# A change to a kernel

A Trainium2 kernel in raw Bass. Each change is traced through the code before it is run; then its result is given, and at the end why.

## The inputs

From the reference program:

~~~python
D_MODEL = 1024
BATCH = 1
SEQ = 2048
DEPTH = 1
DEC_BATCH = 8
DEC_SEQ = 4
PAST_LEN = 16384
PAGE_SIZE = 128
HG_WIDTH = D_MODEL // 2
HG_DK = 128
HG_DV = 128
HG_HEADS = HG_WIDTH // HG_DK
HG_CHUNK = 64
CM_WIDTH = D_MODEL - HG_WIDTH
CM_GROUPS = 4
CM_GROUP_DIM = CM_WIDTH // CM_GROUPS
CM_CHUNK = 128
IN_WIDTH = 4 * HG_WIDTH + 2 * CM_WIDTH
N_MEM = 256
X_HEADS = 4
X_HEAD_DIM = D_MODEL // X_HEADS
D_FF = 4 * D_MODEL
EPS = 1e-6
kernel_name = "hybrid_hgrn2_gmlp_memxattn_step"
_drawn_inputs = setup_inputs
def setup_inputs(seed: int = 0) -> dict:
    key = jax.random.key(seed)
    ks = jax.random.split(key, 32)
    def nrm(k, shape, scale):
        return jax.random.normal(k, shape, jnp.float32) * scale
    def gain(k, shape):
        return 1.0 + 0.02 * jax.random.normal(k, shape, jnp.float32)
    return {
        "x_prompt": nrm(ks[0], (BATCH, SEQ, D_MODEL), 1.0),
        "x_sample": nrm(ks[1], (DEC_BATCH, DEC_SEQ, D_MODEL), 1.0),
        "mem_prompt": nrm(ks[2], (BATCH, N_MEM, D_MODEL), 1.0),
        "state_hgrn": nrm(ks[3], (DEPTH, DEC_BATCH, HG_HEADS, HG_DK, HG_DV), 0.3),
        "cache_mem_k": nrm(ks[4], (DEPTH, DEC_BATCH, N_MEM, X_HEADS, X_HEAD_DIM), 1.0),
        "cache_mem_v": nrm(ks[5], (DEPTH, DEC_BATCH, N_MEM, X_HEADS, X_HEAD_DIM), 1.0),
        "lb_param": nrm(ks[6], (DEPTH + 1, HG_WIDTH), 0.5),
        "g_mix": gain(ks[7], (DEPTH, D_MODEL)),
        "w_in": nrm(ks[8], (DEPTH, D_MODEL, IN_WIDTH), D_MODEL ** -0.5),
        "hg_norm_g": gain(ks[9], (DEPTH, HG_WIDTH)),
        "ln_v_g": gain(ks[10], (DEPTH, CM_WIDTH)),
        "ln_v_b": nrm(ks[11], (DEPTH, CM_WIDTH), 0.02),
        "w_s": nrm(ks[12], (DEPTH, CM_GROUPS, CM_CHUNK, CM_CHUNK), CM_CHUNK ** -0.5),
        "b_s": gain(ks[13], (DEPTH, CM_GROUPS, CM_CHUNK)),
        "w_out": nrm(ks[14], (DEPTH, D_MODEL, D_MODEL), D_MODEL ** -0.5),
        "g_cross": gain(ks[15], (DEPTH, D_MODEL)),
        "g_mem": gain(ks[16], (DEPTH, D_MODEL)),
        "w_cq": nrm(ks[17], (DEPTH, D_MODEL, D_MODEL), D_MODEL ** -0.5),
        "w_ck": nrm(ks[18], (DEPTH, D_MODEL, D_MODEL), D_MODEL ** -0.5),
        "w_cv": nrm(ks[19], (DEPTH, D_MODEL, D_MODEL), D_MODEL ** -0.5),
        "w_co": nrm(ks[20], (DEPTH, D_MODEL, D_MODEL), D_MODEL ** -0.5),
        "g_mlp": gain(ks[21], (DEPTH, D_MODEL)),
        "w_up": nrm(ks[22], (DEPTH, D_MODEL, D_FF), D_MODEL ** -0.5),
        "w_down": nrm(ks[23], (DEPTH, D_FF, D_MODEL), D_FF ** -0.5),
        "g_final": gain(ks[24], (D_MODEL,)),
    }
def setup_inputs(seed=0):
    import zlib
    import numpy as np
    out = dict(_drawn_inputs(seed))
    spreads = {}
    factors = {'hg_norm_g': 8.0,
     'ln_v_g': 7.622,
     'ln_v_b': 7.611,
     'b_s': 6.128,
     'g_cross': 8.0,
     'g_mem': 2.848,
     'g_mlp': 3.258,
     'g_final': 8.174}
    for name, (base, spread) in spreads.items():
        noise = np.random.default_rng([zlib.crc32(name.encode()), seed]).standard_normal(out[name].shape)
        drawn = base * np.exp(spread * noise) if base else spread * noise
        out[name] = __import__('jax').numpy.asarray(drawn.astype(out[name].dtype))
    for name, factor in factors.items():
        out[name] = (out[name] * factor).astype(out[name].dtype)
    return out
~~~

## The kernel

This version passes the check below. Parts that the changes do not touch are left out, as marked.

~~~python
import concourse.bass as bass
from concourse import mybir
from contextlib import ExitStack
F32 = mybir.dt.float32
F32R = mybir.dt.float32r
ACT = mybir.ActivationFunctionType
ALU = mybir.AluOpType
AX = mybir.AxisListType
P = 128
D = 1024
KD = D // P
SEQ = 2048
# ... lines 13 to 15 left out
HG = 512
H = 4
# ... lines 18 to 21 left out
DB, DS = 8, 4
NS = DB * DS
EPS = 1e-6
# ... lines 25 to 27 left out
GROUP = 32
# ... lines 29 to 39 left out
SLV = 3
KV = 3
S_WEIGHTS = ([("zqf", "w_in", 0, 0), ("zig", "w_in", 0, D), ("zuv", "w_in", 0, 2 * D), ("wo", "w_out", 0, 0),
              ("cq", "w_cq", 0, 0), ("co", "w_co", 0, 0)]
             + [(f"up{j}", "w_up", 0, j * D) for j in range(4)] + [(f"dn{j}", "w_down", j * D, 0) for j in range(4)])
S_ORDER = [name for name, *_ in S_WEIGHTS]
# ... lines 46 to 65 left out
        self.sem, self.step, self.prime = sem, step, prime
# ... lines 67 to 76 left out
    def next(self):
        self.n += 1
        return self.n
# ... lines 80 to 92 left out
    for i, job in enumerate(mlp):
        if not last and job in (("dn", 6, 1), ("dn", 7, 1)):
# ... lines 95 to 120 left out
    def did(self, name):
        assert self.names[self.n] == name, (self.names[self.n], name)
        self.n += 1
        return self.sem
# ... lines 125 to 139 left out
def program(nc, I, O):
    jobs = Jobs()
    ctx = ExitStack()
    def sb(name, shape, dt=F32, stack=ctx):
        return stack.enter_context(nc.sbuf_tensor(name, shape, dt))
# ... lines 145 to 149 left out
    with ctx:
# ... lines 151 to 160 left out
        ident = sb("ident", [P, P])
# ... lines 162 to 164 left out
        hgg_row = sb("hgg_row", [P, HG])
# ... lines 166 to 170 left out
        gain = sb("gain", [P, D])
# ... lines 172 to 174 left out
        y0 = sb("y0", [P, 37])
        yt = sb("yt", [P, 37])
        rstd = sb("rstd", [P, 37])
# ... lines 178 to 184 stand in the diff
        a_lo = sb("a_lo", [P, KD, BT], F32R)
        with ExitStack() as z:
            sb("below_xs0", [P, 2 * D], F32, z)
            xs0 = sb("xs0", [NS, D], F32, z)
            xns0 = sb("xns0", [NS, D], F32, z)
        with ExitStack() as z:
            x = sb("x", [P, TT, D], F32, z)
        with ExitStack() as z:
# ... lines 193 to 198 left out
        with ExitStack() as z:
# ... lines 200 to 210 left out
            stats = sb("stats", [P, TT, 6], F32, z)
# ... lines 212 to 231 left out
        with ExitStack() as z:
# ... lines 233 to 237 left out
            wq = sb("wq", [P, 4, D], F32, z)
            sb("mem_nx", [P, 2, D], F32, z)
            wt_hi = [sb(f"wt_hi{i}", [P, KD, P], F32R, z) for i in range(2)]
            wt_lo = [sb(f"wt_lo{i}", [P, KD, P], F32R, z) for i in range(2)]
            mem_raw = [sb(f"mem_raw{i}", [P, 4, 512], F32, z) for i in range(2)]
            ws_raw = sb("ws_raw", [P, H, P], F32, z)
            lbp = sb("lbp", [P, 2, H], F32, z)
# ... lines 245 to 261 stand in the diff
            q_s = sb("q_s", [NS, D], F32, z)
            ca = sb("ca", [P, NM], F32, z)
            relu_s = [sb(f"relu_s{i}", [NS, 512], F32, z) for i in range(2)]
        with ExitStack() as z:
            sb("below_kts", [P, 10 * D], F32, z)
            kts = [sb(f"kts{i}", [P, KD, NM], F32, z) for i in range(2)]
        with ExitStack() as z:
# ... lines 269 to 275 stand in the diff
            below = sb("below_w_s", [P, 16936], F32, z)
            with ExitStack() as y:
                w_s = [sb(f"w_s{i}", [P, 4, D], F32, y) for i in range(2)]
# ... lines 279 to 289 stand in the diff
            with ExitStack() as y:
                sb("below_s_all", [P, 4 * D], F32, y)
                s_all = sb("s_all", [P, DB, NM], F32, y)
# ... lines 293 to 350 left out
        act_sem, dve_sem = sem("act_chain"), sem("dve_chain")
        s_consts_in, xs0_in, xs_in, gain_s_in, s0_in, vn_out, s_out_done = (
            sem(n) for n in ("s_consts_in", "xs0_in", "xs_in", "gain_s_in", "s0_in", "vn_out", "s_out_done"))
        w_s_in = [sem(f"w_s_in{i}") for i in range(2)]
        kv_in = [sem(f"kv_in{i}") for i in range(KV)]
        pe_s, act_s, dve_s = (Steps(sem(n), names) for n, names in (
            ("pe_steps", PE_STEPS), ("act_steps", ACT_STEPS), ("dve_steps", DVE_STEPS)))
        def step(name):
            steps, = (x for x in (pe_s, act_s, dve_s) if name in x.names)
            return steps.sem, steps.names.index(name) + 1
        def own_columns(m):
            return m[:, :, :, 0:DS]
        def of_request(m, k, b):
            return m[:, k].rearrange("p b s -> p (b s)")[:, b * NS:b * NS + NS]
# ... lines 365 to 367 left out
        SQ = slice(0, NS)
        def keys_part(ps, part):
            return ps[:, 2 * part:2 * part + 2, :].rearrange("p a (i m) -> p (a i) m", m=NM)
        def kv_loads(kind, r):
# ... lines 372 to 377 stand in the diff
        def done(pos, job):
            _, _, _, last, n = jobs.of[pos, job]
            if weight_tiles(job):
# ... lines 381 to 420 left out
        def feature_tiles(ps, width=P):
# ... lines 422 to 425 left out
        def _(sp):
# ... lines 427 to 477 left out
            def load_group(g):
                if g >= 3:
                    sp.wait_ge(mem_lo.sem, mem_lo.at(pos, g - 3 if g < 5 else g - 2))
                if g < 8:
                    r0, c0 = (g % 2) * 512, (g % 4 // 2) * 512
                    w = I["w_ck" if g < 4 else "w_cv"][0][r0:r0 + 512, c0:c0 + 512].rearrange("(k p) c -> p k c", p=P)
                    dst = raw_tiles(g)[:]
                else:
                    w = I["w_co"][0][(g - 8) * XD:(g - 7) * XD, :].rearrange("(k p) c -> p k c", p=P)
                    dst = raw_tiles(g)[:].rearrange("p (k a) c -> p k (a c)", k=2)
# ... lines 488 to 571 left out
            def load_product(name):
                _, w, row, col = S_WEIGHTS[S_ORDER.index(name)]
                for i in range(2):
                    sp.dma_start(w_s[i][:], I[w][0][row + 512 * i:row + 512 * i + 512, col:col + D].rearrange(
# ... lines 576 to 579 left out
                             ).then_inc(kv_in[b], 16)
            def load_gain_s(name):
                sp.dma_start(gain_s[:], I[name][0:1, :].broadcast_to([NS, D])).then_inc(gain_s_in, 16)
# ... lines 583 to 591 stand in the diff
                            sp.dma_start(w4[rows, g, :], I["w_s"][0, g, 0:DS, 0:DS].rearrange("t s -> s t")
                                         ).then_inc(s_consts_in, 16)
                        sp.dma_start(b4[rows, :], I["b_s"][0, :, 0:DS].rearrange("g t -> t g")
                                     ).then_inc(s_consts_in, 16)
                load_product("zqf")
            def sample_loads(pos, e):
                if pos == "first":
                    if e in (1, 2):
                        sp.wait_ge(*step(("zqf", "zig")[e - 1]))
                        load_product(("zig", "zuv")[e - 1])
                    if e == 3:
                        sp.wait_ge(*step("zuv"))
                        sp.dma_start(s0[:], I["state_hgrn"][0].rearrange("b h k v -> k b h v")).then_inc(s0_in, 16)
# ... lines 605 to 608 left out
                if pos == "second":
# ... lines 610 to 619 left out
                    if e == 6:
                        sp.wait_ge(*step(f"kt{DB - 1}"))
# ... lines 622 to 681 left out
        def _(pe):
# ... lines 683 to 736 left out
            def to_columns(name, ps, tiles):
                for i, t in enumerate(tiles):
                    m = nc.tensor.transpose(ps[:, i * NS:i * NS + NS], t, ident[0:NS, 0:NS])
                m.then_inc(pe_s.did(name), 1)
            def tiles_of(t, n=KD):
                return [t[:, k * P:k * P + P] for k in range(n)]
# ... lines 743 to 801 left out
            def within_chunk(pos, u):
# ... lines 803 to 807 left out
                for j in range(2):
                    keys, queries = kq[:, 0, c, 2 * p + j], kq[:, 1, c, 2 * p + j]
                    for l in range(LEVELS):
# ... lines 811 to 813 left out
                        for g in range(P // GROUP):
                            own = slice(g * GROUP, g * GROUP + GROUP)
                            if l < GROUP_LEVELS:
                                to = ps[own, 3, (2 * l + j) * GROUP:(2 * l + j + 1) * GROUP]
                                q = queries[:, own]
                                if l:
                                    to, q = (t.rearrange("p (n w) -> p n w", w=w)[:, :, w // 2:] for t in (to, q))
                            else:
# ... lines 822 to 824 left out
                                to, q = ps[own, 2, j * P + right.start:j * P + right.stop], queries[:, right]
# ... lines 826 to 935 left out
            def sample_products(pos, e, point):
# ... lines 937 to 944 left out
                def product(name, src=xt):
                    for i in range(2):
                        pe.wait_ge(w_s_in[i], 16 * (S_ORDER.index(name) + 1))
                    for k in range(KD):
                        for c in range(2):
                            rows = slice((2 * (k % 2) + c) * NS, (2 * (k % 2) + c + 1) * NS)
                            m = nc.tensor.matmul(ps[rows, 0, :], src[:, k, :], w_s[k // 4][:, k % 4, c * 512:c * 512 + 512],
                                                 start=(k < 2), stop=(k >= KD - 2))
                    m.then_inc(pe_s.did(name), 1)
                def keys_transposed(r):
                    b, n = kv_loads("k", r)
                    pe.wait_ge(kv_in[b], 16 * n)
                    for k in range(KD):
                        for t in range(MT):
                            m = nc.tensor.transpose(ps[:, k // 2, (k % 2) * NM + t * P:(k % 2) * NM + t * P + P],
# ... lines 960 to 970 stand in the diff
                        b, n = kv_loads("v", r)
                        pe.wait_ge(kv_in[b], 16 * n)
# ... lines 973 to 980 left out
                if (pos, e, point) == ("first", 1, "b"):
                    pe.wait_ge(*step("zfq"))
                    to_columns("zt", ps[:, 1, :], tiles_of(zfq[:, 0, :], H) + tiles_of(zfq[:, 1, :], H))
                if (pos, e, point) == ("first", 2, "a"):
                    product("zig")
                if (pos, e, point) == ("first", 2, "b"):
                    pe.wait_ge(*step("scaled"))
# ... lines 988 to 1010 stand in the diff
                        m = nc.tensor.matmul(ps[SQ, 1, g * P:g * P + P], ws_s[:, g].rearrange("p b t -> p (b t)"),
                                             vn_s[:, g * P:g * P + P], start=True, stop=True)
                    m.then_inc(pe_s.did("mix"), 1)
                if (pos, e, point) == ("first", 5, "a"):
                    pe.wait_ge(*step("kd_rows"))
                    pe.wait_ge(*step("vm"))
                    states(0)
                if (pos, e, point) == ("first", 5, "b"):
                    pe.wait_ge(*step("new0"))
# ... lines 1020 to 1026 stand in the diff
                if (pos, e, point) == ("second", 1, "b"):
                    pe.wait_ge(*step("xn2"))
                    to_columns("n2", ps[:, 1, :], tiles_of(xns))
# ... lines 1030 to 1032 left out
                if (pos, e, point) == ("second", 2, "b"):
                    pe.wait_ge(*step("q_rows"))
                    to_columns("qt", ps[:, 1, :], tiles_of(q_s))
                if pos == "second" and 3 <= e <= 6:
# ... lines 1037 to 1043 left out
                    if point == "c":
# ... lines 1045 to 1047 left out
                        for i in range(2):
                            for k in (0, 2, 4, 6, 1, 3, 5, 7):
                                rows = slice(k // 2 * NS, k // 2 * NS + NS)
# ... lines 1051 to 1076 left out
                if (pos, e) in ups:
# ... lines 1078 to 1081 left out
                    if point == "b":
                        pe.wait_ge(*step(f"sq{j}"))
# ... lines 1084 to 1090 left out
        def _(act):
            link = Links(act_sem)
            tables = nc.scalar.preload_act_table_set
            def rsqrt(pos, tag, n):
                tables("natural_log_exp_and_others")
                act.wait_ge(var_ready.sem, var_ready.at(pos, tag))
                c = slice(stat(tag), stat(tag) + n)
                nc.scalar.activation(lnv[:, c], var[:, c], ACT.Ln).then_inc(act_sem, 1)
                act.wait_ge(act_sem, link.next())
                nc.scalar.activation(y0[:, c], lnv[:, c], ACT.Exp, scale=-0.5).then_inc(rstd0_ready.sem, 1)
            def squares(tag, tiles, junk):
# ... lines 1102 to 1113 stand in the diff
                nc.scalar.activation(dst, src, ACT.Copy, scale=scale).then_inc(hi_ready.sem, 1)
            def n1_squares(pos, p):
                t = 2 * p
# ... lines 1117 to 1125 left out
            def split_hi(g):
# ... lines 1127 to 1129 left out
                nc.scalar.copy(ring_half(g)[:, :, 0, :], raw_tiles(g)[:]).then_inc(mem_hi.sem, 1)
            def rows_out(name, c):
# ... lines 1132 to 1134 left out
                nc.scalar.copy(kn[c][:], out_of(pos, (name, c))[:, 0:MT, :]).then_inc(evacuated_of(pos, (name, c)), 1)
# ... lines 1136 to 1184 left out
            def sample_scalar(pos, e):
                ps = half[other_half(pos, e)]
                if (pos, e) == ("first", 1):
# ... lines 1188 to 1192 left out
                    nc.scalar.activation(qq_s[:], zt[:, 1], ACT.Sigmoid).then_inc(act_s.did("sig"), 1)
                if (pos, e) == ("first", 2):
                    tables("natural_log_exp_and_others")
                    act.wait_ge(*step("sig"))
                    for h in range(H):
                        ins = nc.scalar.activation(bb_s[:, h, :], bb_s[:, h, :], ACT.Ln, scale=oml[:, h:h + 1],
                                                   bias=lb[:, h:h + 1])
                    ins.then_inc(act_s.did("logf"), 1)
                    act.wait_ge(*step("args"))
                    nc.scalar.activation(dec_s[:], dec_s[:], ACT.Abs).then_inc(act_sem, 1)
                    act.wait_ge(act_sem, link.next())
                    nc.scalar.activation(dec_s[:], dec_s[:], ACT.Exp, scale=-1.0).then_inc(act_s.did("decays"), 1)
                    tables("sigmoid_and_others")
# ... lines 1206 to 1212 stand in the diff
                    nc.scalar.activation(vn_s[:], vn_s[:], ACT.Gelu_apprx_tanh).then_inc(act_s.did("zv_gelu"), 1)
                    nc.scalar.activation(u_s[:], u_s[:], ACT.Gelu_apprx_tanh).then_inc(act_s.did("zu_gelu"), 1)
                    rsqrt_s("ln", 1, var_s, lnv_s, y0_s)
                    act.wait_ge(*step("vn"))
# ... lines 1217 to 1224 stand in the diff
                    act.wait_ge(vn_out, 16)
                if (pos, e) == ("second", 1):
                    rsqrt_s("n2", 1, var_s, lnv_s, y0_s)
                if pos == "second" and 3 <= e <= 6:
                    for i in range(2):
                        r = 2 * (e - 3) + i
                        act.wait_ge(*step(f"kt{r}"))
                        nc.scalar.copy(kts[i][:, 0:4, :], keys_part(ps, 0)).then_inc(act_s.did(f"kts{r}_0"), 1)
                    act.wait_ge(*step(f"sc{e - 3}"))
                    nc.scalar.copy(s_all[:, 2 * (e - 3):2 * (e - 3) + 2, :], ps[:, 0, :].rearrange("p (i m) -> p i m", m=NM)
                                   ).then_inc(act_s.did(f"s_rows{e - 3}"), 1)
                if (pos, e) == ("second", 7):
# ... lines 1237 to 1241 left out
                    ins.then_inc(act_s.did("p_exp"), 1)
                    act.wait_ge(*step("pt"))
                    nc.scalar.copy(p_t[:, 0:8, :], ps[:, 0:2, :].rearrange("p a (i c) -> p (a i) c", c=P)
                                   ).then_inc(act_s.did("pt_0"), 1)
                if (pos, e) == ("third", 1):
                    act.wait_ge(*step("pv0"))
                    nc.scalar.copy(ca[:], ps[:, 0, 0:XD]).then_inc(act_s.did("ca0"), 1)
# ... lines 1249 to 1254 left out
            def block_scalar(pos, b, last):
# ... lines 1256 to 1266 left out
                def unit_out(u):
# ... lines 1268 to 1278 left out
                    for j in range(2):
                        i = 2 * p + j
                        ins = nc.scalar.activation(osq[:, j, :], vv[:, c, i * P:i * P + P], ACT.Square,
                                                   accum_out=ss[:, 4 * c + i:4 * c + i + 1])
# ... lines 1283 to 1333 left out
                def exps(g, t):
                    act.wait_ge(max_ready.sem, max_ready.at(pos, g * TT + t))
                    ps = out_of(pos, ("sc", g))
                    for j in range(2):
                        h = 2 * g + j
                        ins = nc.scalar.activation(pp[:, t, h * NM:h * NM + NM], ps[:, t, j * NM:j * NM + NM], ACT.Exp,
                                                   scale=rstd[:, stat("n2") + t:stat("n2") + t + 1],
# ... lines 1341 to 1373 left out
        def _(dve):
# ... lines 1375 to 1419 left out
                    scaled_row("n1" + "ab"[p], i, xn[:, t + i, :], nx[i][:])
            def n1_lo(pos, p):
                dst, src = pair(pos, p, a_lo)
# ... lines 1423 to 1440 stand in the diff
                nc.vector.tensor_tensor_reduce(out=dst, in0=src, in1=src, scale=1.0, scalar=0.0, op0=ALU.mult, op1=ALU.add,
                                               accum_out=stats[0][SQ, 0:1]).then_inc(dve_sem, 1)
                dve.wait_ge(dve_sem, link.next())
                newton_s(tag, 1, 1.0 / D, stats)
                nc.vector.scalar_tensor_tensor(dst, src, stats[4][SQ, 0:1], g, ALU.mult, ALU.mult
                                               ).then_inc(dve_s.did(name), 1)
            def columns(job, name, ps, n=KD, dst=xt):
                dve.wait_ge(*step(job))
                nc.vector.tensor_copy(dst[:, 0:n, :], ps[:, 0:n * NS].rearrange(
                    "p (k s) -> p k s", s=NS)).then_inc(dve_s.did(name), 1)
            stats_s = (ss_s, var_s, y0_s, yt_s, rstd_s)
            def split_lo(g):
                dve.wait_ge(mem_hi.sem, mem_hi.at(pos, g))
                nc.vector.tensor_tensor(ring_half(g)[:, :, 1, :], raw_tiles(g)[:], ring_half(g)[:, :, 0, :].bitcast(F32),
                                        ALU.subtract).then_inc(mem_lo.sem, 1)
# ... lines 1456 to 1471 left out
            for g in range(1, P // GROUP):
                rows = slice(g * GROUP, g * GROUP + GROUP)
# ... lines 1474 to 1511 left out
            nc.vector.tensor_tensor(ws_t[:], half[1][:, 3, :].rearrange("p (g c) -> p g c", c=P),
                                    masks[:, 7:8, :].to_broadcast([P, H, P]), ALU.mult).then_inc(setup_ready, 1)
# ... lines 1514 to 1525 left out
            def quadrant(ps, c, p):
                return ps[(2 * p + c) * NS:(2 * p + c + 1) * NS, 0, :]
            def product_rows(job, ps, dst):
                dve.wait_ge(*step(job))
                for c in range(2):
                    ins = nc.vector.tensor_copy(dst[c], quadrant(ps, c, 0))
                ins.then_inc(dve_sem, 1)
                dve.wait_ge(dve_sem, link.next())
# ... lines 1534 to 1539 stand in the diff
                    for c in range(2):
                        col = slice(c * 512, c * 512 + 512)
                        ins = nc.vector.tensor_tensor(xs[:, col], quadrant(ps, c, p), xs[:, col], ALU.add)
# ... lines 1543 to 1545 left out
                ins.then_inc(dve_s.did(name), 1)
                dve.wait_ge(*step(name))
            def sample_vector(pos, e):
                ps = half[other_half(pos, e)]
                if (pos, e) == ("first", 1):
                    product_rows("zqf", ps, (zfq[:, 1, :], zfq[:, 0, :])).then_inc(dve_s.did("zfq"), 1)
# ... lines 1552 to 1554 left out
                    nc.vector.tensor_tensor(qq_s[:], qq_s[:], ps[:, 1, H * NS:2 * H * NS].rearrange(
                        "p (h s) -> p h s", s=NS), ALU.mult).then_inc(dve_s.did("qq"), 1)
                if (pos, e) == ("first", 2):
                    dve.wait_ge(*step("logf"))
                    lf = requests(bb_s[:])
                    for t in range(1, DS):
                        nc.vector.tensor_tensor(lf[:, :, t], lf[:, :, t], lf[:, :, t - 1], ALU.add).then_inc(dve_sem, 1)
                        dve.wait_ge(dve_sem, link.next())
                    for l in range(1, SLV):
                        w = 1 << l
                        src, dst = (t.rearrange("p h (n w) -> p (h n) w", w=w) for t in (bb_s[:], dec_s[:, l - 1]))
# ... lines 1566 to 1568 left out
                    nc.vector.tensor_tensor(requests(dec_s[:, SLV]), lf[:, :, DS - 1:DS].to_broadcast(
                        [P, H * DB, DS]), lf, ALU.subtract).then_inc(dve_s.did("args"), 1)
                    dve.wait_ge(*step("decays"))
                    for l in range(1, SLV):
                        w = 1 << l
                        v, k, q = (t.rearrange("p h (n w) -> p (h n) w", w=w) for t in (dec_s[:, l - 1], kk_s[:], qq_s[:]))
                        nc.vector.tensor_tensor(v[:, :, 0:w // 2], v[:, :, 0:w // 2], k[:, :, 0:w // 2], ALU.mult)
                        nc.vector.tensor_tensor(v[:, :, w // 2:w], v[:, :, w // 2:w], q[:, :, w // 2:w], ALU.mult)
                    for h in range(H):
# ... lines 1578 to 1591 stand in the diff
                    product_rows("zuv", ps, (u_s[:], vn_s[:])).then_inc(dve_s.did("zuv_rows"), 1)
                    nc.vector.memset(qe_m[:], 0.0).then_inc(dve_sem, 1)
# ... lines 1594 to 1610 stand in the diff
                    dve.wait_ge(dve_sem, link.next())
                    nc.vector.tensor_tensor(vn_s[:], vn_s[:], lnb_row[SQ, :], ALU.add).then_inc(dve_s.did("vn"), 1)
                    for h in range(H):
                        ins = nc.vector.tensor_tensor(qe_m[:, h, :, 0:DS],
                                                      dec_s[:, SLV - 1, h].rearrange("p (b t) -> p b t", t=DS),
                                                      qq_s[:, h].rearrange("p (b t) -> p b t", t=DS), ALU.mult)
# ... lines 1617 to 1628 stand in the diff
                        col = slice(g * P, g * P + P)
# ... lines 1630 to 1655 stand in the diff
                if (pos, e) == ("second", 1):
                    dve.wait_ge(xs_in, 16)
                    product_added("wo", "x_wo", ps)
                    dve.wait_ge(gain_s_in, 16)
                    norm_s("n2", "xn2", xs[:], xns[:], gain_s[:], stats_s)
                    columns("n2", "xt2", ps[:, 1, :])
                if (pos, e) == ("second", 2):
                    product_rows("cq", ps, (q_s[:, 0:512], q_s[:, 512:D])).then_inc(dve_s.did("q_rows"), 1)
                    columns("qt", "qt_cols", ps[:, 1, :])
                if pos == "second" and 3 <= e <= 6:
                    for i in range(2):
                        r = 2 * (e - 3) + i
                        dve.wait_ge(*step(f"kt{r}"))
                        nc.vector.tensor_copy(kts[i][:, 4:8, :], keys_part(ps, 1)).then_inc(dve_s.did(f"kts{r}_1"), 1)
                if (pos, e) == ("second", 7):
                    dve.wait_ge(*step(f"s_rows{DB // 2 - 1}"))
                    nc.vector.tensor_reduce(mx_s[:], s_all[:], AX.X, ALU.max, negate=True).then_inc(dve_sem, 1)
                    dve.wait_ge(dve_sem, link.next())
                    nc.vector.tensor_scalar(mx_s[:], mx_s[:], ATT_SCALE, None, ALU.mult).then_inc(dve_s.did("max"), 1)
# ... lines 1675 to 1677 left out
                    nc.vector.tensor_tensor(rinv_s[:], rinv_s[:], own[:], ALU.mult).then_inc(dve_sem, 1)
                    dve.wait_ge(dve_sem, link.next())
                    nc.vector.tensor_tensor(s_all[:], s_all[:], rinv_s[:, :, None].to_broadcast([P, DB, NM]), ALU.mult
                                            ).then_inc(dve_s.did("p_rows"), 1)
                    dve.wait_ge(*step("pt"))
                    nc.vector.tensor_copy(p_t[:, 8:16, :], ps[:, 2:4, :].rearrange("p a (i c) -> p (a i) c", c=P)
                                          ).then_inc(dve_s.did("pt_1"), 1)
                if pos == "third" and e in (2, 3):
                    dve.wait_ge(*step(f"pv{e - 1}"))
                    dve.wait_ge(*step("ca0" if e == 2 else "ca1"))
                    nc.vector.tensor_tensor(ca[:], ps[:, 0, 0:XD], ca[:], ALU.add).then_inc(dve_s.did(f"ca{e - 1}"), 1)
# ... lines 1689 to 1712 left out
            def block_vector(pos, last):
# ... lines 1714 to 1759 left out
                def mixed(t):
# ... lines 1761 to 1961 left out
    arrays, I = {}, {}
# ... lines 1963 to 1965 left out
        I[name] = nc.dram_tensor(f"in_{name}", a.shape, _mybir.dt.from_np(a.dtype), kind="ExternalInput").ap()
# ... lines 1967 to 1970 left out
~~~

## The check

Each version is built for the chip and then run in the instruction-level simulator with its race detector on. The run must end, and the outputs must be finite and agree with the reference within bounds. A version can fail by a data race, a semaphore race, a deadlock, NaN or inf, wrong values, a read of memory that it has not written, or a refusal by the build. The simulator fills memory that was never written with NaN and refuses most reads of bytes that still belong to an earlier tile.

## Change 1, to the kernel above

~~~diff
--- before.py
+++ after.py
@@ -178,7 +178,7 @@
         state = sb("state", [P, H, P])
         own = sb("own", [P, DB])
         tri_own = sb("tri_own", [NS, DB, DS])
-        masks_s = sb("masks_s", [NS, SLV, NS])
+        masks_s = sb("masks_s", [P, SLV, NS])
         w4 = sb("w4", [NS, H, DS])
         b4 = sb("b4", [NS, H])
         a_hi = sb("a_hi", [P, KD, BT], F32R)
@@ -245,17 +245,15 @@
             lbm = sb("lbm", [P, H], F32, z)
         with ExitStack() as z:
             sb("below_rows_s", [P, 10 * D], F32, z)
-            v_s, gate_s, u_s, vn_s = (sb(n, [NS, HG], F32, z) for n in ("v_s", "gate_s", "u_s", "vn_s"))
+            u_s, vn_s = (sb(n, [NS, HG], F32, z) for n in ("u_s", "vn_s"))
+            v_s, gate_s, kd_s, o_s = (sb(n, [P, P], F32, z) for n in ("v_s", "gate_s", "kd_s", "o_s"))
             zfq = sb("zfq", [NS, 2, HG], F32, z)
             kk_s, qq_s, bb_s = (sb(n, [P, H, NS], F32, z) for n in ("kk_s", "qq_s", "bb_s"))
             dec_s = sb("dec_s", [P, SLV + 1, H, NS], F32, z)
-            att_s = sb("att_s", [NS, H, NS], F32, z)
+            att_s = sb("att_s", [P, NS], F32, z)
         with ExitStack() as z:
             sb("below_tmp_s", [P, 11 * D], F32, z)
-            tmp_s = sb("tmp_s", [NS, H, SLV, NS], F32, z)
-        with ExitStack() as z:
-            sb("below_kd_s", [P, 12 * D], F32, z)
-            kd_s, o_s = (sb(n, [NS, HG], F32, z) for n in ("kd_s", "o_s"))
+            tmp_s = sb("tmp_s", [P, SLV, NS], F32, z)
         with ExitStack() as z:
             sb("below_xns", [P, 10 * D], F32, z)
             xns = sb("xns", [NS, D], F32, z)
@@ -269,7 +267,7 @@
             sb("below_small_s", [P, 16696], F32, z)
             ws_s = sb("ws_s", [NS, H, DB, DS], F32, z)
             el_s = sb("el_s", [P, H, DB], F32, z)
-            ss_s, var_s, lnv_s, y0_s, yt_s, rstd_s = (sb(n, [NS, H], F32, z) for n in (
+            ss_s, var_s, lnv_s, y0_s, yt_s, rstd_s = (sb(n, [P, H], F32, z) for n in (
                 "ss_s", "var_s", "lnv_s", "y0_s", "yt_s", "rstd_s"))
             st_s, mx_s, sum_s, rinv_s = (sb(n, [P, DB], F32, z) for n in ("st_s", "mx_s", "sum_s", "rinv_s"))
         with ExitStack() as z:
@@ -279,11 +277,11 @@
                 xt = sb("xt", [P, KD, NS], F32, y)
             with ExitStack() as y:
                 s0 = sb("s0", [P, DB, H, P], F32, y)
-                vm = sb("vm", [NS, DB, HG], F32, y)
+                vm = sb("vm", [P, DB, P], F32, y)
             with ExitStack() as y:
                 sb("below_qe_m", [P, 4 * D], F32, y)
                 qe_m = sb("qe_m", [P, H, DB, SG], F32, y)
-                osq_s = sb("osq_s", [NS, HG], F32, y)
+                osq_s = sb("osq_s", [P, P], F32, y)
             with ExitStack() as y:
                 kv = [sb(f"kv{i}", [P, MT, D], F32, y) for i in range(KV)]
                 p_t = sb("p_t", [P, DB * MT, P], F32, y)
@@ -372,6 +370,8 @@
             order = [r % 2 for r in range(DB)] + [i for g in V_GROUPS for i in range(len(g))]
             n = r + (DB if kind == "v" else 0)
             return order[n], sum(i == order[n] for i in order[:n + 1])
+        def head_rows(h):
+            return slice(h * NS, h * NS + NS)
         def other_half(pos, e):
             h, *_ = jobs.of[pos, ("up", e)]
             return 1 - h
@@ -583,9 +583,9 @@
             def first_sample_loads():
                 with nc.allow_non_contiguous_dma(reason="small constants"):
                     for h in range(H):
-                        sp.dma_start(own[h * NS:h * NS + NS, :], I["c_own"]).then_inc(s_consts_in, 16)
+                        sp.dma_start(own[head_rows(h), :], I["c_own"]).then_inc(s_consts_in, 16)
+                        sp.dma_start(masks_s[head_rows(h)], I["c_masks_s"]).then_inc(s_consts_in, 16)
                     sp.dma_start(tri_own[:], I["c_tri_own"]).then_inc(s_consts_in, 16)
-                    sp.dma_start(masks_s[:], I["c_masks_s"]).then_inc(s_consts_in, 16)
                     for r in range(DB):
                         rows = slice(r * DS, r * DS + DS)
                         for g in range(H):
@@ -960,11 +960,9 @@
                                                     kv[b][:, t, k * P:k * P + P], ident[:])
                     m.then_inc(pe_s.did(f"kt{r}"), 1)
                 def states(i):
-                    for j in range(4 * i, 4 * i + 4):
-                        h, r0 = divmod(j, 2)
-                        col = slice(h * P, h * P + P)
-                        m = nc.tensor.matmul(ps[:, j % 4, :], kd_s[:, col], vm[:, 4 * r0:4 * r0 + 4, col], start=True,
-                                             stop=True)
+                    for h in range(H):
+                        rows = head_rows(h)
+                        m = nc.tensor.matmul(ps[:, h, :], kd_s[rows, :], vm[rows, 4 * i:4 * i + 4, :], start=True, stop=True)
                     m.then_inc(pe_s.did(f"st{i}"), 1)
                 def attended(i):
                     for j, r in enumerate(V_GROUPS[i]):
@@ -988,23 +986,23 @@
                     for h in range(H):
                         for l in range(SLV):
                             lhs, rhs = (kk_s[:, h, :], qq_s[:, h, :]) if l == 0 else [dec_s[:, l - 1, h, :]] * 2
-                            c = (h * SLV + l) * NS
-                            m = nc.tensor.matmul(ps[SQ, 1, c:c + NS], lhs, rhs, start=True, stop=True)
+                            m = nc.tensor.matmul(ps[head_rows(h), 1, l * NS:l * NS + NS], lhs, rhs, start=True, stop=True)
                     m.then_inc(pe_s.did("lv"), 1)
                     for h in range(H):
-                        m = nc.tensor.transpose(ps[SQ, 2, h * P:h * P + P], dec_s[:, SLV, h, :], ident[:])
+                        m = nc.tensor.matmul(ps[head_rows(h), 2, 0:P], dec_s[:, SLV, h, :], ident[:], start=True, stop=True)
                     m.then_inc(pe_s.did("kt"), 1)
                 if (pos, e, point) == ("first", 3, "a"):
                     product("zuv")
                 if (pos, e, point) == ("first", 4, "a"):
                     pe.wait_ge(s0_in, 16)
                     pe.wait_ge(*step("qe"))
+                    for r in range(DB):
+                        for h in range(H):
+                            nc.tensor.matmul(ps[head_rows(h), 0, 0:P], of_request(qe_m, h, r), s0[:, r, h, :],
+                                             start=(r == 0), stop=False)
                     for h in range(H):
-                        o = ps[SQ, 0, h * P:h * P + P]
-                        nc.tensor.matmul(o, att_s[:, h, :], v_s[:, h * P:h * P + P], start=True, stop=False)
-                        for r in range(DB):
-                            m = nc.tensor.matmul(o, of_request(qe_m, h, r), s0[:, r, h, :], start=False,
-                                                 stop=(r == DB - 1))
+                        rows = head_rows(h)
+                        m = nc.tensor.matmul(ps[rows, 0, 0:P], att_s[rows, :], v_s[rows, :], start=False, stop=True)
                     m.then_inc(pe_s.did("o"), 1)
                 if (pos, e, point) == ("first", 4, "b"):
                     for g in range(H):
@@ -1020,7 +1018,8 @@
                     states(1)
                 if (pos, e, point) == ("first", 6, "a"):
                     pe.wait_ge(*step("mixed"))
-                    to_columns("ot", ps[:, 0, :], tiles_of(o_s, H) + tiles_of(u_s, H))
+                    nc.tensor.transpose(ps[:, 0, 0:P], o_s[:], ident[:])
+                    to_columns("ot", ps[:, 0, P:2 * P], tiles_of(u_s, H))
                 if (pos, e, point) == ("second", 1, "a"):
                     pe.wait_ge(*step("xt_ot"))
                     product("wo")
@@ -1102,12 +1101,12 @@
                 for i, t in enumerate(tiles):
                     ins = nc.scalar.activation(junk[i], t, ACT.Square, accum_out=ss[:, stat(tag) + i:stat(tag) + i + 1])
                 ins.then_inc(ssq_ready.sem, 1)
-            def rsqrt_s(tag, n, v, l, y):
+            def rsqrt_s(tag, n, v, l, y, rows=SQ):
                 tables("natural_log_exp_and_others")
                 act.wait_ge(*step("var_" + tag))
-                nc.scalar.activation(l[SQ, 0:n], v[SQ, 0:n], ACT.Ln).then_inc(act_sem, 1)
+                nc.scalar.activation(l[rows, 0:n], v[rows, 0:n], ACT.Ln).then_inc(act_sem, 1)
                 act.wait_ge(act_sem, link.next())
-                nc.scalar.activation(y[SQ, 0:n], l[SQ, 0:n], ACT.Exp, scale=-0.5
+                nc.scalar.activation(y[rows, 0:n], l[rows, 0:n], ACT.Exp, scale=-0.5
                                      ).then_inc(act_s.did("rstd_" + tag), 1)
             def round_hi(pos, job, dst, src, scale=1.0):
                 act.wait_ge(*done(pos, job))
@@ -1206,7 +1205,7 @@
                     act.wait_ge(*step("zig_rows"))
                     nc.scalar.activation(gate_s[:], gate_s[:], ACT.Sigmoid).then_inc(act_s.did("gate"), 1)
                     act.wait_ge(*step("kt"))
-                    nc.scalar.copy(kd_s[:], ps[SQ, 2, :]).then_inc(act_s.did("kd_rows"), 1)
+                    nc.scalar.copy(kd_s[:], ps[:, 2, 0:P]).then_inc(act_s.did("kd_rows"), 1)
                 if (pos, e) == ("first", 3):
                     tables("gelu_apprx_tanh_and_others")
                     act.wait_ge(*step("zuv_rows"))
@@ -1217,8 +1216,8 @@
                     act.dma_start(O[6][0].rearrange("b t c -> (b t) c"), vn_s[:]).then_inc(vn_out, 16)
                 if (pos, e) == ("first", 4):
                     act.wait_ge(*step("o"))
-                    nc.scalar.copy(o_s[:], ps[SQ, 0, :]).then_inc(act_s.did("o_rows"), 1)
-                    rsqrt_s("o", H, var_s, lnv_s, y0_s)
+                    nc.scalar.copy(o_s[:], ps[:, 0, 0:P]).then_inc(act_s.did("o_rows"), 1)
+                    rsqrt_s("o", 1, var_s, lnv_s, y0_s, slice(0, P))
                 if (pos, e) == ("first", 5):
                     act.wait_ge(*step("new1"))
                     act.dma_start(O[3][0].rearrange("b h k v -> k b h v"), s0[:]).then_inc(s_out_done, 16)
@@ -1423,18 +1422,18 @@
                 rest_lo(pos, ("n1", p), dst, pair(pos, p, a_hi)[0], src)
             pos = "mem"
             dve.wait_ge(mem_in, 48)
-            def newton_s(tag, n, inv, stats):
+            def newton_s(tag, n, inv, stats, rows=SQ):
                 sq, v, y, t, r = stats
                 if inv:
-                    nc.vector.tensor_scalar(v[SQ, 0:n], sq[SQ, 0:n], inv, EPS, ALU.mult, ALU.add
+                    nc.vector.tensor_scalar(v[rows, 0:n], sq[rows, 0:n], inv, EPS, ALU.mult, ALU.add
                                             ).then_inc(dve_s.did("var_" + tag), 1)
                 dve.wait_ge(*step("rstd_" + tag))
-                nc.vector.scalar_tensor_tensor(t[SQ, 0:n], y[SQ, 0:n], -0.5, y[SQ, 0:n], ALU.mult, ALU.mult
+                nc.vector.scalar_tensor_tensor(t[rows, 0:n], y[rows, 0:n], -0.5, y[rows, 0:n], ALU.mult, ALU.mult
                                                ).then_inc(dve_sem, 1)
                 dve.wait_ge(dve_sem, link.next())
-                nc.vector.tensor_tensor(t[SQ, 0:n], t[SQ, 0:n], v[SQ, 0:n], ALU.mult).then_inc(dve_sem, 1)
+                nc.vector.tensor_tensor(t[rows, 0:n], t[rows, 0:n], v[rows, 0:n], ALU.mult).then_inc(dve_sem, 1)
                 dve.wait_ge(dve_sem, link.next())
-                nc.vector.scalar_tensor_tensor(r[SQ, 0:n], t[SQ, 0:n], 1.5, y[SQ, 0:n], ALU.add, ALU.mult
+                nc.vector.scalar_tensor_tensor(r[rows, 0:n], t[rows, 0:n], 1.5, y[rows, 0:n], ALU.add, ALU.mult
                                                ).then_inc(dve_sem, 1)
                 dve.wait_ge(dve_sem, link.next())
             def norm_s(tag, name, src, dst, g, stats):
@@ -1534,6 +1533,20 @@
                 for c in range(2):
                     ins = nc.vector.tensor_tensor(dst[c], quadrant(ps, c, 1), dst[c], ALU.add)
                 return ins
+            def product_head_rows(job, ps, dst):
+                dve.wait_ge(*step(job))
+                for p in range(2):
+                    for c in range(2):
+                        for h in range(H):
+                            to, part = dst[c][head_rows(h), :], quadrant(ps, c, p)[:, h * P:h * P + P]
+                            if p == 0:
+                                ins = nc.vector.tensor_copy(to, part)
+                            else:
+                                ins = nc.vector.tensor_tensor(to, part, to, ALU.add)
+                    if p == 0:
+                        ins.then_inc(dve_sem, 1)
+                        dve.wait_ge(dve_sem, link.next())
+                return ins
             def product_added(job, name, ps):
                 dve.wait_ge(*step(job))
                 for p in range(2):
@@ -1578,14 +1591,13 @@
                         nc.vector.tensor_copy(el_s[:, h, :],
                                               dec_s[:, SLV - 1, h].rearrange("p (b t) -> p b t", t=DS)[:, :, DS - 1])
                     nc.vector.tensor_tensor(dec_s[:, SLV], dec_s[:, SLV], kk_s[:], ALU.mult).then_inc(dve_s.did("scaled"), 1)
-                    product_rows("zig", ps, (v_s[:], gate_s[:])).then_inc(dve_s.did("zig_rows"), 1)
-                    dve.wait_ge(s_consts_in, 16 * (H + 2 + 5 * DB))
+                    product_head_rows("zig", ps, (v_s, gate_s)).then_inc(dve_s.did("zig_rows"), 1)
+                    dve.wait_ge(s_consts_in, 16 * (2 * H + 1 + 5 * DB))
                     dve.wait_ge(*step("lv"))
-                    nc.vector.tensor_tensor(tmp_s[:], ps[SQ, 1, 0:H * SLV * NS].rearrange("p (h l s) -> p h l s", l=SLV, s=NS),
-                                            masks_s[:, None, :, :].to_broadcast([NS, H, SLV, NS]), ALU.mult
-                                            ).then_inc(dve_sem, 1)
+                    nc.vector.tensor_tensor(tmp_s[:], ps[:, 1, 0:SLV * NS].rearrange("p (l s) -> p l s", s=NS),
+                                            masks_s[:], ALU.mult).then_inc(dve_sem, 1)
                     dve.wait_ge(dve_sem, link.next())
-                    nc.vector.tensor_reduce(att_s[:], tmp_s[:].rearrange("p h l s -> p h s l"), AX.X, ALU.add
+                    nc.vector.tensor_reduce(att_s[:], tmp_s[:].rearrange("p l s -> p s l"), AX.X, ALU.add
                                             ).then_inc(dve_s.did("att"), 1)
                 if (pos, e) == ("first", 3):
                     dve.wait_ge(*step("att"))
@@ -1594,17 +1606,19 @@
                     nc.vector.tensor_tensor(ws_s[:], w4[:, :, None, :].to_broadcast([NS, H, DB, DS]),
                                             tri_own[:, None, :, :].to_broadcast([NS, H, DB, DS]), ALU.mult)
                     dve.wait_ge(*step("gate"))
-                    nc.vector.tensor_tensor(gate_s[:], gate_s[:], hgg_row[SQ, :], ALU.mult)
+                    for h in range(H):
+                        rows = head_rows(h)
+                        nc.vector.tensor_tensor(gate_s[rows, :], gate_s[rows, :], hgg_row[rows, h * P:h * P + P], ALU.mult)
                     dve.wait_ge(*step("zv_gelu"))
                     nc.vector.bn_stats(st_s[SQ, 0:6], vn_s[:]).then_inc(dve_sem, 1)
                     link.next()
                     dve.wait_ge(dve_sem, link.next())
-                    nc.vector.tensor_copy(yt_s[:, 0:1], st_s[SQ, 0:1])
+                    nc.vector.tensor_copy(yt_s[SQ, 0:1], st_s[SQ, 0:1])
                     nc.vector.bn_aggr(st_s[SQ, 6:8], st_s[SQ, 0:6]).then_inc(dve_sem, 1)
                     dve.wait_ge(dve_sem, link.next())
-                    nc.vector.tensor_scalar(var_s[:, 0:1], st_s[SQ, 7:8], EPS, None, ALU.add).then_inc(dve_s.did("var_ln"), 1)
+                    nc.vector.tensor_scalar(var_s[SQ, 0:1], st_s[SQ, 7:8], EPS, None, ALU.add).then_inc(dve_s.did("var_ln"), 1)
                     newton_s("ln", 1, None, stats_s)
-                    nc.vector.tensor_scalar(vn_s[:], vn_s[:], st_s[SQ, 6:7], rstd_s[:, 0:1], ALU.subtract, ALU.mult
+                    nc.vector.tensor_scalar(vn_s[:], vn_s[:], st_s[SQ, 6:7], rstd_s[SQ, 0:1], ALU.subtract, ALU.mult
                                             ).then_inc(dve_sem, 1)
                     dve.wait_ge(dve_sem, link.next())
                     nc.vector.tensor_tensor(vn_s[:], vn_s[:], lng_row[SQ, :], ALU.mult).then_inc(dve_sem, 1)
@@ -1617,12 +1631,10 @@
                     ins.then_inc(dve_s.did("qe"), 1)
                 if (pos, e) == ("first", 4):
                     dve.wait_ge(*step("o_rows"))
-                    nc.vector.tensor_tensor(osq_s[:], o_s[:], o_s[:], ALU.mult).then_inc(dve_sem, 1)
+                    nc.vector.tensor_tensor_reduce(out=osq_s[:], in0=o_s[:], in1=o_s[:], scale=1.0, scalar=0.0, op0=ALU.mult,
+                                                   op1=ALU.add, accum_out=ss_s[:, 0:1]).then_inc(dve_sem, 1)
                     dve.wait_ge(dve_sem, link.next())
-                    nc.vector.tensor_reduce(ss_s[:], osq_s[:].rearrange("p (h c) -> p h c", h=H), AX.X, ALU.add
-                                            ).then_inc(dve_sem, 1)
-                    dve.wait_ge(dve_sem, link.next())
-                    newton_s("o", H, 1.0 / P, stats_s)
+                    newton_s("o", 1, 1.0 / P, stats_s, slice(0, P))
                     dve.wait_ge(*step("mix"))
                     dve.wait_ge(*step("zu_gelu"))
                     for g in range(H):
@@ -1630,26 +1642,22 @@
                         ins = nc.vector.scalar_tensor_tensor(u_s[:, col], ps[SQ, 1, col], b4[:, g:g + 1], u_s[:, col],
                                                              ALU.add, ALU.mult)
                     ins.then_inc(dve_s.did("mixed_cm"), 1)
-                    for h in range(H):
-                        col = slice(h * P, h * P + P)
-                        ins = nc.vector.scalar_tensor_tensor(o_s[:, col], o_s[:, col], rstd_s[:, h:h + 1], gate_s[:, col],
-                                                             ALU.mult, ALU.mult)
-                    ins.then_inc(dve_s.did("mixed"), 1)
+                    nc.vector.scalar_tensor_tensor(o_s[:], o_s[:], rstd_s[:, 0:1], gate_s[:], ALU.mult, ALU.mult
+                                                   ).then_inc(dve_s.did("mixed"), 1)
                     for h in range(H):
                         ins = nc.vector.tensor_tensor(s0[:, :, h, :], s0[:, :, h, :],
                                                       el_s[:, h, :, None].to_broadcast([P, DB, P]), ALU.mult)
                     ins.then_inc(dve_sem, 1)
                 if (pos, e) == ("first", 5):
-                    nc.vector.tensor_tensor(vm[:], v_s[:, None, :].to_broadcast([NS, DB, HG]),
-                                            own[SQ, :, None].to_broadcast([NS, DB, HG]), ALU.mult
+                    nc.vector.tensor_tensor(vm[:], v_s[:, None, :].to_broadcast([P, DB, P]),
+                                            own[:, :, None].to_broadcast([P, DB, P]), ALU.mult
                                             ).then_inc(dve_s.did("vm"), 1)
                     dve.wait_ge(dve_sem, link.next())
                     for i in range(2):
                         dve.wait_ge(*step(f"st{i}"))
-                        for j in range(4 * i, 4 * i + 4):
-                            h, r0 = divmod(j, 2)
-                            t = s0[:, 4 * r0:4 * r0 + 4, h, :]
-                            ins = nc.vector.tensor_tensor(t, ps[:, j % 4, :].rearrange("p (b v) -> p b v", v=P), t, ALU.add)
+                        for h in range(H):
+                            t = s0[:, 4 * i:4 * i + 4, h, :]
+                            ins = nc.vector.tensor_tensor(t, ps[:, h, :].rearrange("p (b v) -> p b v", v=P), t, ALU.add)
                         ins.then_inc(dve_s.did(f"new{i}"), 1)
                 if (pos, e) == ("first", 6):
                     columns("ot", "xt_ot", ps[:, 0, :])
~~~

### Trace

1. The diff, hunk by hunk.
 - `masks_s` grows to 128 partitions.
 - `v_s`, `gate_s`, `kd_s`, `o_s` become `[P, P]` (head h on partitions 32h to 32h+31) and follow `u_s`, `vn_s`. `att_s` is `[P, NS]`. `tmp_s` is `[P, SLV, NS]`, still above `below_tmp_s`. The `below_kd_s` block goes.
 - The statistics tiles take 128 partitions; `vm` and `osq_s` are reshaped; `head_rows` is new.
 - SP: four `masks_s` loads on `s_consts_in`.
 - PE: `states`, `lv` (bank 1), `kt` (bank 2, now a matmul), `o` (bank 0) and `ot` (bank 0).
 - ACT: `rsqrt_s` takes rows; the `kd_s` and `o_s` copies change.
 - DVE: `newton_s` rows, `product_head_rows`, the mask product, gate, o norm, `vm` and the state adds.

2. Constants. Loads per head: 2·4 = 8; `tri_own` 1; per request 4 `w4` and 1 `b4`, 5·8 = 40. Total 49, times 16 = 784. The wait is `16 * (2 * H + 1 + 5 * DB)` = 784. It takes the full count, so no partial arrival can pass it. All four 32-row blocks of `masks_s` and `own` are written.

3. `lv` and `kt`. For h=0, l=0 the output is partitions 0-31, columns 0-31 of bank 1; for h=3, l=2 it is partitions 96-127, columns 64-95. Each is a single `start=True` group. Does a later start in a quadrant destroy earlier columns? The Trainium skill's PSUM page says that first_mm clears the written-bits and not the data, and nothing accumulates here. For `kt`, `dec_s[:, SLV, h, :]` transposed times `ident` gives 32 rows by 128 columns at partition 32h, which ACT copies whole after `kt`. Both close.

4. `o`. At r=0 each quadrant gets `start=True`; r=1 to 7 accumulate; the last matmul per head has K=32 from `att_s[rows, :]` and `v_s[rows, :]`, with `start=False`. A start in quadrant 1 does not touch quadrant 0, since the zero region is bank by quadrant. `att_s` is [source, query], so the product is indexed by query as before. The PE waits on `qe`, a later count of the DVE step semaphore than `att` and `zig_rows`. The arithmetic is right if `v_s` still holds its values.

5. `states(i)`. For h, rows 32h of `kd_s` (32×128) meet `vm[rows, 4i:4i+4, :]` (512 columns) into bank h. i=0 covers requests 0-3, i=1 covers 4-7. DVE adds bank h into `s0[:, 4 * i:4 * i + 4, h, :]`, which matches. `states(1)` waits on `new0`. Different row tiles use different banks.

6. `ot`. The 128×128 transpose of `o_s` puts head h at columns 32h; `u_s` tiles land at 128 + 32i. `columns` reads 8·32 = 256 columns, k = 0..7 in feature order. Closed.

7. `product_head_rows`. p=0: 8 copies, the last one increments, one wait. p=1: 8 adds, with `quadrant(ps, c, 1)` in PSUM and `to` in SBUF. The hang rule needs two SBUF tensor inputs in different quadrants; only one is in SBUF here. The gate product has two SBUF inputs, both starting at 32h. One `link.next()` answers one increment.

8. The o norm. One increment on the `tensor_tensor_reduce`, one wait, then `newton_s` over 128 rows. The old second increment and its wait leave together. `var_o` and `rstd_o` still pair with ACT's `rsqrt_s("o", 1, ...)`. The ln path is pinned to `SQ` on both sides, including `yt_s[SQ, 0:1]`.

9. Addresses. The `with ExitStack() as z` blocks that hold these tiles start at the same base, which the `below_*` fillers presuppose. In floats per partition, before: `v_s` 10240-10752, `gate_s` to 11264, `u_s` 11264-11776, `vn_s` to 12288, `zfq` 12288-13312. `tmp_s` at 11·1024 = 11264 was 4·3·32 = 384 long, so it lay inside `u_s`, which is filled only at ("first", 3), after `dve.wait_ge(*step("att"))`.
 After: `u_s` 10240-10752, `vn_s` 10752-11264, `v_s` 11264-11392, `gate_s` 11392-11520, `kd_s` 11520-11648, `o_s` 11648-11776, `zfq` 11776-12800, `att_s` 13696-13728.

10. Is the new `tmp_s` still over something dead? It starts at 11264 and is 3·32 = 96 long, so it spans 11264-11360 on all 128 partitions. That is columns 0-95 of `v_s`. In ("first", 2) the order is `product_head_rows("zig", ps, (v_s, gate_s))`, then `nc.vector.tensor_tensor(tmp_s[:], ...)`. So `v_s` is filled, and then three quarters of each row is replaced by masked scores. No later printed line writes `v_s` again.

11. Who reads it? The `o` matmul takes `v_s[rows, :]` at ("first", 4), and the `vm` product takes `v_s[:, None, :]` at ("first", 5). Both come after the `tmp_s` write. Values 0-95 of every head are masked scores, finite, so the within-chunk part of o and the new states are wrong. The state goes out as `O[3]`, and o flows through `wo` into the decode output.

12. Could the overlap be reported as a race first? The PE read is ordered behind both DVE writes by `qe`. The two DVE writes themselves are on one in-order engine with only the `s_consts_in` and `lv` waits between them, neither of which covers the `v_s` adds. The skill's Vector page says that the next op does not start until the pipe empties, unless it is not held; it measures stale reads, not write-after-write. Four gate adds also stand between the last `v_s` add and the `tmp_s` write. A report there is possible but not shown by the lines.

13. Other aliases. `xns` (10240-11264) now lies over `u_s` and `vn_s`. `u_s` is read by `ot` before `xt_ot`; the `vn_s` DMA is closed on ACT by `act.wait_ge(vn_out, 16)`, and the onward order to DVE runs through lines left out. `vm` at 4·D in its block overlays `qe_m`, whose last read precedes `o_rows`. Neither is a demonstrated fault.

14. Weighing. The certain fault on every schedule is `tmp_s` over `v_s`: finite data, initialised bytes, wrong contents. A same-engine write-after-write report is the second possibility. The forecast is wrong values in the new states and the decode rows.

Verdict before the run: it gives wrong values (chance of passing: 4 in 100).

### Result

The version failed with a data race.

~~~text
RaceCondition: Single-core race (core 0)
WRITE(tmp_s) without proper synchronization with prior op WRITE(v_s) which is DVE instruction #482, but this WRITE is only synchronized with DVE instructions through #481.
Prior Instruction I-21010 : DVE TensorTensor wait:S[dve_chain]>=86 out=[dt.float32@v_s_set:[[128, 32], [1, 128]]] in=[dt.float32@half0_set+131072:[[2048, 32], [1, 128]], dt.float32@v_s_set:[[128, 32], [1, 128]]] op=AluOpType.add 
Current Instruction I-21020 : DVE TensorTensor wait:S[pe_steps]>=5 out=[dt.float32@tmp_s_set:[[96, 128], [1, 96]]] in=[dt.float32@half0_set+512:[[2048, 128], [1, 96]], dt.float32@masks_s_set:[[96, 128], [1, 96]]] op=AluOpType.mult  update:S[dve_chain]++1
~~~

## Trying a fix

Steps 10 and 12 found this fault: `tmp_s` at float 11264 lies over columns 0-95 of `v_s`. I-21010 is the `v_s` add, DVE #482; I-21020 is the mask product, ordered only through #481. A wait would leave `v_s` overwritten, so `tmp_s` needs bytes of its own.

~~~diff
--- before.py
+++ after.py
@@ -252,6 +252,4 @@
             dec_s = sb("dec_s", [P, SLV + 1, H, NS], F32, z)
             att_s = sb("att_s", [P, NS], F32, z)
-        with ExitStack() as z:
-            sb("below_tmp_s", [P, 11 * D], F32, z)
             tmp_s = sb("tmp_s", [P, SLV, NS], F32, z)
         with ExitStack() as z:
~~~

`tmp_s` moves to 13728-13824, right after `att_s`, clear of every other tile in its block. The passing version held `dec_s` at 13696-14208 on all 128 partitions there, already in ("first", 2), so its neighbours in time should be safe and no space total grows. The remaining risk is a hidden second fault: `xns` now over `vn_s`, whose output DMA must be ordered before the DVE's write through left-out lines, or the row-tiled matmuls. Chance of passing: 77 in 100.

The patched version passed the check.

The run confirms that giving `tmp_s` floats of its own removes the race and that nothing hidden behind it fails this check; the patched version was not run on a chip. The patch cures the fault and adds no wait. It gives up the overlay of `tmp_s` on another sample tile, 96 floats per partition, and keeps the rest of the change. The printed lines show no second place to mend.

## Why change 1 failed

The deciding rule is the check's: a DVE write that overlaps an earlier DVE write needs a wait or an explicit drain that covers the earlier one. Before the change `tmp_s` lay inside `u_s`, which was filled only after `dve.wait_ge(*step("att"))`. On a chip the code would do harm even in program order, since the scores destroy `v_s` data that the `o` matmul and `vm` read later (not run).

The trace in hindsight. Steps 9 to 11 found the overlap correctly; steps 12 and 14 misjudged how it is met first. Step 12 called a report "possible but not shown by the lines", resting on the pipe emptying and on four gate adds in between. Neither is a wait.

The same step had already noted that the `s_consts_in` and `lv` waits do not cover the `v_s` adds, which is the race condition itself. The printed code showed the discipline: `product_head_rows` waits on `dve_sem` between its p=0 copies and p=1 adds, and DVE waits on it again between the mask product and `tensor_reduce`.

The Trainium skill's Vector page calls the drain a start-to-start gap and not a data-visibility fence. Its measurements there are stale reads, so they do not clear a write after a write. Step 14 then ranked wrong values first, although a race detector stops at the unordered write before any output is compared.

Step 13 cleared the other aliases only as far as the printed lines go. The patched version keeps them, `xns` over `u_s` and `vn_s` included, and passed.

To carry over. When a change repacks buffers placed by filler offsets, recompute every overlay; if a DVE write overlaps an earlier DVE write with no wait covering it, forecast the race report ahead of wrong values.
